# One transformer layer with three mixer branches and seven-product matrix multiplies

A Trainium2 kernel in Tile, and a series of changes to it. Each change is traced through the code, then its result is given.

The kernel normalises the input, runs the input projection, three sequence mixers, a gated merge, an output projection, and a gated feed-forward part with a down projection. Large products use a seven-product block scheme: `combos` or `blocks1` forms the moving operands into `big` groups, `prep` forms the weight sums, and `compute` accumulates hi/lo split matmuls in PSUM. `gemms` prepares two items ahead of the one it computes, and `after` hooks advance `combos` as products finish. Buffers are tagged slots (`raw`, `ws`, `sc`, `sh`, `sl`, `u`, `c`) that a tile takes at its first write and gives back after its last reader. Semaphores follow from the tracked reads and writes, so the main risk is a circle of tiles that wait for one another's slots.

## The inputs

The reference program's inputs, by name, type and shape:

~~~text
x: float32 [1, 1024, 1024]
norm_mix: float32 [1, 1024]
w_in: float32 [1, 1024, 12312]
b_gate: float32 [1, 3, 1024]
gla_w_lr: float32 [1, 16, 512]
gla_b_lr: float32 [1, 512]
gla_norm: float32 [1, 1024]
mlstm_conv_w: float32 [1, 4, 1024]
mlstm_conv_b: float32 [1, 1024]
mlstm_wq: float32 [1, 256, 4, 4]
mlstm_wk: float32 [1, 256, 4, 4]
mlstm_wv: float32 [1, 256, 4, 4]
mlstm_w_i: float32 [1, 3072, 4]
mlstm_b_i: float32 [1, 4]
mlstm_w_f: float32 [1, 3072, 4]
mlstm_b_f: float32 [1, 4]
mlstm_skip: float32 [1, 1024]
mlstm_norm: float32 [1, 1024]
fox_b_f: float32 [1, 8]
w_branch: float32 [1, 3, 1024, 1024]
w_out: float32 [1, 1024, 1024]
norm_ffn: float32 [1, 1024]
ffn_w_up: float32 [1, 1024, 5632]
ffn_conv_w: float32 [1, 3, 5632]
ffn_conv_b: float32 [1, 5632]
ffn_w_down: float32 [1, 2816, 1024]
norm_final: float32 [1024]
~~~

## The kernel

This version passes the check below. Parts that the changes do not touch are left out, as marked.

~~~python
from contextlib import ExitStack
import concourse.bass as bass
import concourse.tile as tile
from concourse import mybir
F32 = mybir.dt.float32
F32R = mybir.dt.float32r
BF16 = mybir.dt.bfloat16
I32 = mybir.dt.int32
AF = mybir.ActivationFunctionType
ALU = mybir.AluOpType
PSUM = bass.MemoryType.PSUM
P = 128
T = 1024
D = 1024
KT = 8
NFF = 22
EPS = 1e-6
BIG = 1e30
COLS = {}
_n = 0
for _name, _count in (
    ("nm", 8), ("nf", 8), ("bg", 24), ("blr", 4), ("gn", 8), ("cw", 32), ("cb", 8),
# ... lines 23 to 26 left out
NCOLS = _n
U_MX, U_MZ, U_GLA, U_FOX, U_GATE = 0, 8, 16, 40, 72
MAP_IN = {1: 0, 2: 1, 5: 2, 6: 3, 3: 4, 7: 5, 4: 6}
MAP_FF = {1: 3, 2: 4, 5: 0, 6: 1, 3: 2, 7: 5, 4: 6}
ORDER = (1, 5, 6, 2, 7, 3, 4)
ROUND = (1, 2, 5, 6, 3, 7, 4)
LAG = 1
ROLL_BR = (0, 1, 2, 3, 4)
ROLL_DN = (3, 4, 0, 1, 2, 5, 6)
DN_CHUNKS = (8, 8, 6)
class Job:
    def __init__(self, src1, src2, xc, post, name, nk=4, done=None, wide=False, acc=None, load=None, kept=None):
        self.src, self.xc, self.post, self.name, self.nk = (src1, src2), xc, post, name, nk
        self.done, self.wide, self.acc, self.load = done, wide, acc, load
        self.kept = kept
        self.raw, self.w, self.after = None, {}, {}
        self.second, self.held, self.inplace, self.sum1 = False, None, False, None
def products(jobs, lead=0, tail=0):
    yield from rounds(jobs[:lead])
    prev = None
    for j in jobs[lead:len(jobs) - tail]:
        yield j, 1
        yield j, 5
        if prev is not None:
            yield prev, 3
        yield j, 6
        if prev is not None:
            yield prev, 4
        yield j, 2
        yield j, 7
        prev = j
    if not tail:
        yield prev, 3
        yield prev, 4
        return
    last = list(rounds(jobs[len(jobs) - tail:]))
    yield last[0]
    yield prev, 3
    yield last[1]
    yield prev, 4
    yield from last[2:]
def rounds(jobs, ps=ROUND):
    for p in ps:
        for j in jobs:
            yield j, p
class Kern:
    def __init__(self, ctx, tc, a):
        self.ctx, self.tc, self.nc, self.a = ctx, tc, tc.nc, a
        self.written = set()
        self.const = ctx.enter_context(tc.tile_pool(name="const", bufs=1))
        self.dram = ctx.enter_context(tc.tile_pool(name="dram", bufs=1, space=bass.MemoryType.DRAM))
        self.psa = ctx.enter_context(tc.tile_pool(name="psa", bufs=4, space=PSUM))
        self.psg = ctx.enter_context(tc.tile_pool(name="psg", bufs=4, space=PSUM))
        self.big = ctx.enter_context(tc.tile_pool(name="big", bufs=1, reuse_waits="tile"))
        self.swp = ctx.enter_context(tc.tile_pool(name="swp", bufs=1, reuse_waits="tile"))
        self.raw2 = self.sums = None
    def setup(self):
        c, nc, a = self.const, self.nc, self.a
        cst = c.tile([P, 3, P], F32, name="cst")
        nc.sync.dma_start(out=cst, in_=a["consts"][:, 1:4, :])
        self.mposT, self.mneg, self.m01T = (cst[:, i, :] for i in range(3))
        self.cols = c.tile([P, NCOLS], F32, name="cols")
        nc.sync.dma_start(out=self.cols, in_=a["cols"])
        self.mhalf = c.tile([P, 16], F32, name="mhalf")
        nc.gpsimd.memset(self.mhalf, -0.5)
        self.ones = c.tile([P, P], F32, name="ones")
        nc.gpsimd.memset(self.ones, 1.0)
        self.hb = c.tile([P, 24], F32, name="hb")
        nc.vector.tensor_scalar(self.hb, self.col("bg", 0, 24), 0.5, None, op0=ALU.mult)
        self.hgn = c.tile([P, 8], F32, name="hgn")
        nc.vector.tensor_scalar(self.hgn, self.col("gn", 0, 8), 0.5, None, op0=ALU.mult)
        self.hsk = c.tile([P, 8], F32, name="hsk")
# ... lines 99 to 101 left out
        else:
            self.y_d = self.dram.tile([3, KT, P, T], F32, name="y_d")
        self.g_d = self.dram.tile([24, P, T], F32, name="g_d")
        for n, c in (("z_d", 8), ("gq_d", 4), ("gk_d", 4), ("r_d", 8), ("fq_d", 8), ("fk_d", 8), ("fo_d", 8),
                     ("xc_d", 8), ("gv_d", 8), ("fv_d", 8)):
            setattr(self, n, self.dram.tile([c, P, T], F32, name=n))
        self.qk_d = self.dram.tile([4, 8, P, 4, P], F32, name="qk_d")
        self.mv_d = self.dram.tile([4, P, 8, 258], F32, name="mv_d")
        self.x2_d = self.dram.tile([8, P, D], F32, name="x2_d")
        self.f_d = self.dram.tile([NFF, P, T], F32, name="f_d")
        self.glr_d = self.dram.tile([16, T], F32, name="glr_d")
        self.nf_d = self.dram.tile([8, T], F32, name="nf_d")
    def col(self, name, i, n=1, p0=0, p1=P):
        o = COLS[name] + i
        return self.cols[p0:p1, o:o + n]
    def pg(self):
        return self.psg.tile([P, 512], F32, tag="s", name="pg")
    def group(self, g, dt, name):
        return self.big.tile([P, 4, 2, 512] if dt is F32R else [P, 4, T], dt, tag=f"g{g}", name=name)
    def pa(self):
        return self.psa.tile([P, 512], F32, tag="a", name="pa")
    def mm(self, out, lhsT, rhs, start, stop, skip=False):
        self.nc.tensor.matmul(out, lhsT=lhsT, rhs=rhs, start=start, stop=stop, skip_group_check=skip)
    def tr(self, out, in_):
        k = in_.shape[0]
        self.nc.tensor.transpose(out=out, in_=in_, identity=self.ident[:k, :k])
    def split(self, src, hi, lo, eng=None):
        self.nc.scalar.copy(out=hi, in_=src)
        (eng or self.nc.vector).tensor_tensor(out=lo, in0=src, in1=hi.bitcast(F32), op=ALU.subtract)
    def rsqrt(self, out, ss, scale, tmp, n):
        nc = self.nc
        nc.vector.tensor_scalar(tmp, ss, scale, EPS, op0=ALU.mult, op1=ALU.add)
        nc.gpsimd.tensor_tensor(out=out, in0=tmp, in1=self.mhalf[:, :n], op=ALU.pow)
    def pair(self, u, xc, kinds, name, keys):
        w = self.a["w_in"]
        return Job(w[u], w[u + 1], xc, self.to_dram(kinds), name, done=lambda: self.written.update(keys))
    def stream(self, xc):
# ... lines 139 to 151 left out
        for h in range(4):
            def dst(m, h=h):
                if 2 * h + m not in self.xms:
                    self.xms[2 * h + m] = self.mp.tile([P, T], F32, tag="xm", name="xm", bufs=3)
                return self.xms[2 * h + m]
# ... lines 157 to 176 left out
    def norm(self, x, pool, vec):
        nc = self.nc
        junk = pool.tile([P, D], BF16, tag="xs", name="junk", bufs=4)
        sm = pool.tile([P, 3], F32, tag="sm", name="sm", bufs=4)
# ... lines 181 to 191 left out
    def turn4(self, xs, k):
        ps = self.pa()
        for i, x in enumerate(xs):
            self.tr(ps[:, i * P:(i + 1) * P], x[:, k * P:(k + 1) * P])
        return ps
    def blocks0(self, xs, pool, gain):
        nc = self.nc
        b = {}
        for n, k in enumerate((0, 4, 1, 5, 2, 6, 3, 7)):
            ps = self.turn4(xs, k)
            b[k] = pool.tile([P, 512], F32, tag=f"b{k}", name=f"b{k}")
# ... lines 203 to 208 left out
    def put(self, xc, n, i, src, base, eng=None):
        if n not in xc:
            xc[n] = {}
            xc["t", n] = self.group(base[n], F32R, f"x{n}")
        t = xc["t", n][:, i, :, :]
        self.split(src, t[:, 0, :], t[:, 1, :], eng)
        xc[n][i] = (t[:, 0, :], t[:, 1, :])
    def blocks1(self, xs, b, pool, gain, xc, base, qtile, ttile):
        nc = self.nc
        t1, b22 = [], []
        for i in range(4):
            ps = self.turn4(xs, i)
            t = ttile(i)
            nc.vector.scalar_tensor_tensor(out=t, in0=ps, scalar=self.col(gain, i), in1=b[i],
                                           op0=ALU.mult, op1=ALU.subtract)
            t1.append(t)
            self.put(xc, 5, i, t, base)
        yield
        for i in range(4):
            ps = self.turn4(xs, 4 + i)
            q = qtile(i)
            nc.scalar.activation(q, ps, AF.Copy, scale=self.col(gain, 4 + i))
            b22.append(q)
            nc.vector.tensor_tensor(out=t1[i], in0=q, in1=t1[i], op=ALU.subtract)
            self.put(xc, 6, i, t1[i], base)
        yield
        for i in range(4):
            self.put(xc, 3, i, b22[i], base)
        yield
        for i in range(4):
            nc.gpsimd.tensor_tensor(out=b[i], in0=t1[i], in1=b[i], op=ALU.subtract)
            self.put(xc, 7, i, b[i], base)
        yield
        for i in range(4):
            nc.gpsimd.tensor_tensor(out=b[4 + i], in0=b[4 + i], in1=t1[i], op=ALU.subtract)
            self.put(xc, 4, i, b[4 + i], base)
        yield
    def start(self, pool, xc, stream):
        xs = []
        def load(tt):
            x = pool.tile([P, D], F32, tag="x", name="x", bufs=4)
            self.nc.sync.dma_start(out=x, in_=self.a["x"][tt * P:(tt + 1) * P, :])
            return x
        xs = [load(0)]
        self.ident = self.const.tile([P, P], F32, name="ident")
# ... lines 254 to 268 left out
        for _ in self.blocks1(xs, b, pool, "nm", xc, MAP_IN,
                                           lambda i: pool.tile([P, 512], F32, tag=f"q{i}", name=f"b22_{i}"),
                                           lambda i: pool.tile([P, 512], F32, tag="xs", name="t1", bufs=4)):
            for _ in range(2):
                next(stream)
    def misc(self, pool, xc):
        nc = self.nc
        wm = pool.tile([P, 8, 40], F32, name="wm")
        nc.sync.dma_start(out=wm, in_=self.a["w_misc"])
        wh = pool.tile([P, 8, 40], F32R, name="wmh")
        wl = pool.tile([P, 8, 40], F32R, name="wml")
        self.split(wm, wh, wl)
        glr = pool.tile([16, T], F32, name="glr")
        z = pool.tile([8, T], F32, name="fxz")
        e = pool.tile([8, T], F32, name="fxe")
# ... lines 284 to 304 left out
    def log_sigmoid(self, out, z, e):
        nc = self.nc
        nc.scalar.activation(e, z, AF.Abs)
        nc.scalar.activation(e, e, AF.Exp, scale=-1.0)
        nc.scalar.activation(e, e, AF.Ln, bias=1.0)
        nc.vector.scalar_tensor_tensor(out=out, in0=z, scalar=0.0, in1=e, op0=ALU.min, op1=ALU.subtract)
    def mx_post(self, mp, gx, pre):
        nc, a = self.nc, self.a
        wif = mp.tile([P, 24, 8], F32, name="wif")
        nc.sync.dma_start(out=wif, in_=a["wif"])
        u = mp.tile([P, 8, 2, 8], F32, name="u")
        uh = mp.tile([P, 8, 40], F32R, name="uh")
        ul = mp.tile([P, 8, 40], F32R, name="ul")
        for t in (uh, ul):
            nc.gpsimd.memset(t.bitcast(F32), 0.0)
        for j in range(8):
            bt = mp.tile([P, 3, P], F32, tag="bt", name="bt", bufs=2)
# ... lines 322 to 330 left out
        for h in range(4):
            bd = mp.tile([P, 2, 2, P], F32, tag="th", name="bd")
            nc.sync.dma_start(out=bd, in_=a["bdqk"][h])
            bh = mp.tile([P, 2, 2, P], F32R, tag="bh", name="bh")
            bl = mp.tile([P, 2, 2, P], F32R, tag="bl", name="bl")
            self.split(bd, bh, bl)
            vst = mp.tile([P, 8, 258], F32, tag="vst", name="vst")
            nc.gpsimd.memset(vst[:, :, 256:258], 1.0)
            for jj in range(2):
# ... lines 340 to 343 left out
                bv = mp.tile([P, 136], F32, tag="bv", name="bv", bufs=2)
                nc.sync.dma_start(out=bv[:, 0:P], in_=a["bdv"][j])
                nc.vector.tensor_copy(out=bv[:, P:136], in_=u[:, j, 1, :])
                acc = mp.tile([P, T], F32, tag="acc", name="acc", bufs=2)
# ... lines 348 to 369 left out
                for hf in (1, 0):
                    sl = slice(hf * 512, hf * 512 + 512)
                    th = mp.tile([P, 512], F32, tag="th", name="th")
# ... lines 373 to 375 left out
                    ah = mp.tile([P, 512], F32R, tag="ah", name="ah", bufs=2)
                    al = mp.tile([P, 512], F32R, tag="al", name="al", bufs=2)
# ... lines 378 to 383 left out
                for hf, (ah, al) in zip((1, 0), halves):
                    for w in range(2):
# ... lines 386 to 388 left out
                        st = self.stp.tile([P, 512], F32, tag="st", name="qkst", bufs=4)
# ... lines 390 to 401 left out
    def mgate(self, mp, gx, pre, rcols, decb, mw_d):
        nc = self.nc
        gp = mp.tile([40, 512], F32, name="gp")
# ... lines 405 to 410 left out
        gt = mp.tile([P, 2, 8, 4], F32, name="gt")
# ... lines 412 to 420 left out
        r = mp.tile([32, 10, P], F32, name="r")
# ... lines 422 to 426 left out
        s = mp.tile([32, 8], F32, name="scol")
# ... lines 428 to 433 left out
        gm = mp.tile([1, 64], F32, name="gm")
        nc.vector.tensor_copy(out=gm, in_=ps[0:1, 0:64])
        ms = mp.tile([1, 36], F32, name="ms")
# ... lines 437 to 456 left out
        dg = mp.tile([32, 32], F32, name="dg")
# ... lines 458 to 468 left out
    def mlstm(self, pool, rcols, decb, mw_d):
        nc, a = self.nc, self.a
        N = 32
        qks, vas, mbs, qss, Pms, kws, nums = ({} for _ in range(7))
        state = [None]
        def split2(src, name, bufs, eng=None):
            hi = pool.tile(list(src.shape), F32R, tag=f"{name}h", name=f"{name}h", bufs=bufs)
            lo = pool.tile(list(src.shape), F32R, tag=f"{name}l", name=f"{name}l", bufs=bufs)
            self.split(src, hi, lo, eng)
            return hi, lo
        def load(g):
            h, c = divmod(g, 8)
            qks[g] = qk = pool.tile([P, 4, P], F32, tag="qk", name="qk", bufs=2)
            nc.sync.dma_start(out=qk, in_=self.qk_d[h, c])
            mw = pool.tile([P, 2, P], F32, tag="mw", name="mw", bufs=3)
            nc.sync.dma_start(out=mw, in_=mw_d[c, h].partition_broadcast(P))
            va = pool.tile([P, 258], F32, tag="va", name="va", bufs=3)
# ... lines 486 to 491 left out
        def scale(g):
            c = g % 8
            vas[g] = split2(vas[g], "va", 2, nc.gpsimd)
            if c:
                qs = pool.tile([P, 2, P], F32, tag="qs", name="qs", bufs=1)
# ... lines 497 to 499 left out
        def local(g):
# ... lines 501 to 505 left out
            if c < 7:
                for kc in range(2):
                    self.tr(ps[:, 256 + kc * P:256 + (kc + 1) * P], qk[:, 2 + kc, :])
                kh = pool.tile([P, 256], F32R, tag="kh", name="kh", bufs=2)
                kl = pool.tile([P, 256], F32R, tag="kl", name="kl", bufs=2)
# ... lines 511 to 515 left out
            Pm = pool.tile([P, P], F32, tag="Pm", name="Pm", bufs=2)
# ... lines 517 to 519 left out
        def carry(g):
# ... lines 521 to 533 left out
            if c < 7:
                kh, kl = kws.pop(g)
                Cn = pool.tile([P, 2, 258], F32, tag="C", name="C", bufs=2)
# ... lines 537 to 549 left out
            if c % 4 == 0:
                nums[g // 4] = pool.tile([P, 4, 258], F32, tag="num", name="num", bufs=2)
            nc.scalar.copy(out=nums[g // 4][:, c % 4, 0:257], in_=pi[:, 0:257])
        def finish(hh):
            h, hf = divmod(hh, 2)
            num = nums.pop(hh)
            sm = pool.tile([P, 4, 4], F32, tag="sm", name="sm", bufs=2)
# ... lines 557 to 562 left out
            junk = pool.tile([P, 256], BF16, tag="junk", name="junk")
# ... lines 564 to 573 left out
            for kc in range(2):
                j = 2 * h + kc
                self.need(("z", j))
                xr = pool.tile([P, 512], F32, tag="xr", name="xr")
                nc.sync.dma_start(out=xr, in_=self.xc_d[j][:, sl])
                zs = pool.tile([P, 512], F32, tag="zs", name="zs")
# ... lines 580 to 611 left out
    def tick(self, side):
        for g in list(side):
            if next(g, self) is self:
                side.remove(g)
    def need(self, key):
        assert key in self.written, key
    def gla(self, pool):
        nc, a = self.nc, self.a
        att = [pool.tile([P, P], F32, name=f"att{i}") for i in range(2)]
# ... lines 621 to 623 left out
        N = 32
        halves, vs, os_, kms, qxs, kss, kts, ats = ({} for _ in range(8))
        S = pool.tile([P, 256], F32, name="S")
        state = [None]
        def split2(src, name, bufs, eng=None):
            hi = pool.tile(list(src.shape), F32R, tag=f"{name}h", name=f"{name}h", bufs=bufs)
            lo = pool.tile(list(src.shape), F32R, tag=f"{name}l", name=f"{name}l", bufs=bufs)
            self.split(src, hi, lo, eng)
            return hi, lo
        def prologue(hh):
            h, hf = divmod(hh, 2)
            sl = slice(hf * 512, hf * 512 + 512)
            z = pool.tile([P, 512], F32, tag="z", name="z", bufs=2)
            e1 = pool.tile([P, 512], F32, tag="e1", name="e1", bufs=2)
            gw = pool.tile([16, 640], F32, tag="gw", name="gw")
# ... lines 639 to 653 left out
            dec = pool.tile([P, 4, 2], F32, tag="dec", name="dec", bufs=2)
            nc.vector.tensor_copy(out=dec, in_=e1.rearrange("p (c g t) -> p c g t", g=2, t=64)[:, :, :, 63])
            d12 = pool.tile([P, 4], F32, tag="d12", name="d12", bufs=2)
            nc.vector.tensor_tensor(out=d12, in0=dec[:, :, 0], in1=dec[:, :, 1], op=ALU.mult)
            yield
            x = pool.tile([P, 512], F32, tag="rs", name="gq", bufs=3)
# ... lines 660 to 662 left out
            x = pool.tile([P, 512], F32, tag="rs", name="gk", bufs=3)
# ... lines 664 to 668 left out
        def values(hh):
            h, q = divmod(hh, 2)
            vs[hh] = [[pool.tile([P, 2, 256], F32R, tag=f"v{w}", name=f"v{w}", bufs=3) for w in "hl"] for _ in range(2)]
            for i in range(2):
                self.need(("gv", 2 * h + i))
                vr = pool.tile([P, 512], F32, tag="rs", name="vr", bufs=3)
# ... lines 675 to 683 left out
        def prep(g):
# ... lines 685 to 688 left out
            kms[g] = km = pool.tile([P, P], F32, tag="km", name="km", bufs=2)
            nc.gpsimd.tensor_scalar(km[:, 0:64], ki[:, t0], dec[:, c, 0:1], None, op0=ALU.mult)
            nc.gpsimd.tensor_copy(out=km[:, 64:128], in_=ki[:, t1])
            if g % 8:
                qx = pool.tile([P, P], F32, tag="qx", name="qx", bufs=2)
# ... lines 694 to 696 left out
            if g % 8 < 7:
                kss[g] = ks = pool.tile([P, P], F32, tag="ks", name="ks", bufs=2)
# ... lines 699 to 711 left out
        def carry(g):
# ... lines 713 to 735 left out
            o = pool.tile([P, 256], F32, tag="o", name="o", bufs=6)
            os_.setdefault(g // 4, []).append(o)
            nc.scalar.copy(out=o, in_=po)
        def finish(hh):
            h, hf = divmod(hh, 2)
            o = os_.pop(hh)
            sm = pool.tile([P, 3, 4], F32, tag="sm", name="sm", bufs=2)
            junk = pool.tile([P, 256], BF16, tag="km", name="junk", bufs=2)
# ... lines 744 to 750 left out
            for kc in range(2):
                j = 2 * h + kc
                rs = pool.tile([P, 512], F32, tag="rs", name="rs", bufs=3)
# ... lines 754 to 794 left out
    def fox(self, pool):
# ... lines 796 to 798 left out
        def load_k(h):
            self.need(("fk", h))
            nf = pool.tile([P, T], F32, tag="nf", name="nf")
            nc.sync.dma_start(out=nf, in_=self.nf_d[h, :].partition_broadcast(P))
            kh = pool.tile([P, T], F32R, tag="kh", name="kh")
            kl = pool.tile([P, T], F32R, tag="kl", name="kl")
            for hf in range(2):
                sl = slice(512 * hf, 512 * hf + 512)
                x = pool.tile([P, 512], F32, tag="fin", name="fin")
# ... lines 808 to 810 left out
        def load_v(h):
            self.need(("fv", h))
            xs = []
            for q in range(2):
                x = pool.tile([P, 512], F32, tag="fin", name="fv", bufs=1)
# ... lines 816 to 818 left out
            vh = pool.tile([P, 8, P], F32R, tag="vh", name="vh")
            vl = pool.tile([P, 8, P], F32R, tag="vl", name="vl")
# ... lines 821 to 828 left out
        def load_q(u):
            h, p = u
            self.need(("fq", h))
            x = pool.tile([P, 256], F32, tag="qin", name="qin")
            nc.sync.dma_start(out=x, in_=self.fq_d[h][:, 256 * p:256 * p + 256])
            qh = pool.tile([P, 256], F32R, tag="qh", name="qh", bufs=2)
            ql = pool.tile([P, 256], F32R, tag="ql", name="ql", bufs=2)
# ... lines 836 to 839 left out
        def probs(u, g):
# ... lines 841 to 847 left out
            nfm = pool.tile([P, P], F32, tag="nfm", name="nfm")
            nc.gpsimd.tensor_tensor(out=nfm, in0=nf[:, ts_], in1=self.mneg, op=ALU.add)
            W = 1024 if p % 2 else 768
            L = pool.tile([P, W], F32, tag=f"L{p % 2}", name="L", bufs=2)
            sm = pool.tile([P, 8], F32, tag="smx", name="smx", bufs=4)
# ... lines 853 to 879 left out
        def turn(u, c):
            h, p = u
            hi = pool.tile([P, 2, 256], F32R, tag="pth", name="pth", bufs=2)
            lo = pool.tile([P, 2, 256], F32R, tag="ptl", name="ptl", bufs=2)
# ... lines 884 to 897 left out
        def mix(u, c):
# ... lines 899 to 909 left out
            if c == p:
                tq = slice(p * 256, p * 256 + 256)
                og = pool.tile([P, 256], F32, tag="og", name="og")
# ... lines 913 to 951 left out
    def combos(self, n, block, xc, base, order, ytile, ttile, engs):
        nc = self.nc
        ts = [None] * n
        due = []
        def load(kh, i, hf):
            t = ytile()
            nc.sync.dma_start(out=t, in_=block(kh, i, hf))
            return t
        for p in order:
            for i in range(n):
                if p == 1:
                    src = load(0, i, 0)
                elif p == 2:
                    src = load(1, i, 0)
                elif p == 3:
                    src = load(1, i, 1)
                elif p == 5:
                    b = load(0, i, 0)
                    src = ts[i] = ttile(i)
                    nc.sync.dma_start(out=src, in_=block(0, i, 1))
                    engs[p].tensor_tensor(out=src, in0=src, in1=b, op=ALU.subtract)
                elif p == 6:
                    b = load(1, i, 1)
                    src = ts[i]
                    engs[p].tensor_tensor(out=src, in0=b, in1=src, op=ALU.subtract)
                elif p == 7:
                    src = load(0, i, 0)
                    engs[p].tensor_tensor(out=src, in0=ts[i], in1=src, op=ALU.subtract)
                else:
                    src = load(1, i, 0)
                    engs[p].tensor_tensor(out=src, in0=src, in1=ts[i], op=ALU.subtract)
                due.append((p, i, src))
                if len(due) > LAG:
                    q, m, t = due.pop(0)
                    self.put(xc, q, m, t, base)
                yield
        while due:
            q, m, t = due.pop(0)
            self.put(xc, q, m, t, base)
    def merge_job(self, env, n, b, p, xc):
        nc, a = self.nc, self.a
        def post(m, hf, x, y):
            pool, mg = env["late"], env["mg"]
            j = 2 * p + m
            sl = slice(512 * (1 - hf), 512 * (1 - hf) + 512)
            th = pool.tile([P, 512], F32, tag="gth", name="gth", bufs=2)
            nc.sync.dma_start(out=th, in_=self.g_d[8 * b + j][:, sl])
            if y is not None:
                t = x if (m, hf) == (1, 1) else y
                nc.vector.tensor_tensor(out=t, in0=x, in1=y, op=ALU.add)
                x = t
            o = mg[j // 4][:, j % 4, sl]
            nc.vector.scalar_tensor_tensor(out=th if n else o, in0=th, scalar=1.0, in1=x, op0=ALU.add, op1=ALU.mult)
            if n:
                nc.gpsimd.tensor_tensor(out=o, in0=o, in1=th, op=ALU.add)
        def kept(nm):
            return env["late"].tile([P, 512], F32, tag="s5", name=nm, bufs=4) if nm == "s5" else None
        return Job(a["w_br"][8 * b + 2 * p], a["w_br"][8 * b + 2 * p + 1], xc, post, "br", wide=True, kept=kept)
    def out_job(self, env, p, xc, rows, done):
        nc = self.nc
        def load(job):
            mg = env["mg"]
            for i in range(2):
                rows[2 * p + i] = r = self.raw_tile(job, "x2")
                nc.sync.dma_start(out=r, in_=self.a["x"][(2 * p + i) * P:(2 * p + i + 1) * P, :])
            return [mg[kh][:, :, (2 * p + i) * P:(2 * p + i + 1) * P] for i in range(2) for kh in range(2)]
        def acc(m, hf, b):
            o = rows[2 * p + m][:, 512 * hf:512 * hf + 512]
            nc.vector.scalar_tensor_tensor(out=o, in0=b, scalar=0.5, in1=o, op0=ALU.mult, op1=ALU.add)
        return Job(None, None, xc, None, "wo", wide=True, acc=acc, load=load, done=lambda: done(p))
    def wsplit(self, a, nm):
        hi = self.swp.tile([P, 512], F32R, tag="sh", name=f"{nm}h", bufs=4)
        lo = self.swp.tile([P, 512], F32R, tag="sl", name=f"{nm}l", bufs=4)
        self.split(a, self.like(hi, a), self.like(lo, a))
        return hi, lo
    def like(self, t, a):
        if len(a.shape) == 2:
            return t[:, 0:a.shape[1]]
        return t[:, 0:a.shape[1] * a.shape[2]].rearrange("p (j t) -> p j t", t=a.shape[2])
    def prod(self, bank, w, x, start, nk):
        wh, wl = w
        n = nk
        for k in range(n):
            ks = slice(k * P, (k + 1) * P)
            xh, xl = x[k]
            self.mm(bank, wh[:, ks], xh, start and k == 0, False, True)
            self.mm(bank, wh[:, ks], xl, False, False, True)
            self.mm(bank, wl[:, ks], xh, False, k == n - 1, True)
    def raw_tile(self, job, name):
        if job.second:
            return self.raw2.tile([P, T], F32, tag="raw2", name=name, bufs=4)
        return self.swp.tile([P, T], F32, tag="raw", name=name, bufs=4)
    def load_w(self, job):
        if job.load is not None:
            job.raw = job.load(job)
            return
        H = P * job.nk
        raw = []
        for src in job.src:
            r = self.raw_tile(job, f"{job.name}_raw")
            self.nc.sync.dma_start(out=r[:, 0:2 * H] if len(src.shape) == 2 else
                                   r[:, 0:2 * H].rearrange("p (j t) -> p j t", t=P), in_=src)
            raw.append(r)
        job.raw = [raw[i][:, H * k:H * k + H] for i in range(2) for k in range(2)]
    def prep(self, job, p):
        a11, a12, a21, a22 = job.raw
        def comb(t, a, b, op, nm):
            if t is None:
                if job.held is not None:
                    t = job.held(nm)
                else:
                    t = self.swp.tile([P, 512], F32, tag="ws", name=nm, bufs=3)
                t = self.like(t, a11)
            self.nc.gpsimd.tensor_tensor(out=t, in0=a, in1=b, op=op)
            return t
        place = job.sum1 if job.inplace and p != 5 else None
        if p == 1:
            src = a11
# ... lines 1070 to 1082 left out
    def compute(self, job, p):
        nc, post, acc = self.nc, job.post, job.acc
        x = job.xc[p]
        def bank():
            return self.pa() if job.wide else self.pg()
        def keep(b, nm):
            t = job.kept(nm) if job.kept is not None else None
            if t is None:
                t = self.swp.tile([P, 512], F32, tag="sc", name=nm, bufs=4)
            nc.scalar.copy(out=t, in_=b)
            return t
        if p == 1:
            job.x = self.pg()
        elif p == 5:
            job.z = bank()
        elif p == 2:
            job.y = bank()
        b = {1: "x", 6: "x", 7: "x", 4: "x", 5: "z", 3: "z", 2: "y"}[p]
        b = getattr(job, b)
        self.prod(b, job.w.pop(p), x, p in (1, 5, 2), job.nk)
        if acc is not None:
            if p == 1 or p == 2:
                acc(0, 0, b)
# ... lines 1106 to 1127 left out
        for f in job.after.get(p, ()):
            f()
    def gemms(self, seq):
        due = []
        while True:
            while len(due) <= AHEAD:
                nxt = next(seq, None)
                if nxt is None:
                    break
                job, p = nxt
                if job.raw is None:
                    self.load_w(job)
                self.prep(job, p)
                due.append(nxt)
            if not due:
                return
            self.compute(*due.pop(0))
            yield
    def to_tiles(self, outs):
        nc = self.nc
        def post(m, hf, x, y):
            dst = outs(m)[:, 512 * hf:512 * hf + 512]
            if y is None:
                nc.scalar.copy(out=dst, in_=x)
            else:
                nc.vector.tensor_tensor(out=dst, in0=x, in1=y, op=ALU.add)
        return post
    def to_dram(self, kinds):
        nc, st = self.nc, self.stp
        def post(m, hf, x, y):
            kind, dst, arg = kinds[m]
            sl = slice(512 * hf, 512 * hf + 512)
            t = st.tile([P, 512], F32, tag="st", name="st", bufs=4)
            src = x
            if y is not None:
                nc.vector.tensor_tensor(out=t, in0=x, in1=y, op=ALU.add)
                src = t
            if kind == "raw":
                if y is None:
                    nc.scalar.copy(out=t, in_=x)
            elif kind == "tanh":
                if arg is None:
                    nc.scalar.activation(t, src, AF.Tanh, scale=0.5)
                else:
                    nc.scalar.activation(t, src, AF.Tanh, scale=0.5, bias=arg)
            elif kind == "silu":
                th = t if y is None else x if (m, hf) == (1, 1) else y
                nc.scalar.activation(th, src, AF.Tanh, scale=0.5)
                nc.vector.scalar_tensor_tensor(out=t, in0=th, scalar=1.0, in1=src, op0=ALU.add, op1=ALU.mult)
            nc.sync.dma_start(out=dst[:, sl], in_=t)
        return post
    def row_norm(self, pool, x, tt):
        nc = self.nc
        sm = pool.tile([P, 3], F32, tag="sm", name="sm", bufs=4)
        junk = pool.tile([P, D], BF16, tag="junk", name="junk", bufs=1)
        nc.sync.dma_start(out=self.x2_d[tt], in_=x)
        nc.scalar.activation(junk, x, AF.Square, accum_out=sm[:, 0:1])
        self.rsqrt(sm[:, 2:3], sm[:, 0:1], 1.0 / D, sm[:, 1:2], 1)
        nc.vector.tensor_scalar(x, x, sm[:, 2:3], None, op0=ALU.mult)
    def ffn_jobs(self, xc, tiles, bg):
        nc, a = self.nc, self.a
        def act(j, pool, ua, ug):
            cs = []
            for u, m in ((ua, j), (ug, NFF + j)):
                c = pool().tile([P, T], F32, tag="c", name="c", bufs=3)
                nc.scalar.activation(c, u, AF.Identity, scale=self.col("fw", 88 + m), bias=self.col("fb", m))
                yield
                for tap in range(2):
# ... lines 1196 to 1198 left out
                    yield
                cs.append(c)
            ca, cg = cs
            th = pool().tile([P, T], F32, tag="fth", name="fth", bufs=1)
            nc.scalar.activation(th, cg, AF.Tanh, scale=0.5)
            yield
            nc.vector.scalar_tensor_tensor(out=cg, in0=th, scalar=1.0, in1=cg, op0=ALU.add, op1=ALU.mult)
            yield
            nc.vector.scalar_tensor_tensor(out=ca, in0=cg, scalar=0.5, in1=ca, op0=ALU.mult, op1=ALU.mult)
            nc.sync.dma_start(out=self.f_d[j], in_=ca)
            yield
        for j in range(NFF):
            us = {}
            def dst(m, j=j, us=us):
                if m not in us:
                    us[m] = tiles(j, m)
                return us[m]
            def done(j=j, us=us):
                bg.append(act(j, lambda: tiles.pool, us[0], us[1]))
            yield Job(a["w_up"][j], a["w_up"][NFF + j], xc, self.to_tiles(dst), "up", done=done, wide=True)
    def down_job(self, p, k0, nk, acc, wait, xc):
        nc = self.nc
        def add(m, hf, b):
            def run():
                o = acc[2 * p + m][:, 512 * hf:512 * hf + 512]
                nc.vector.tensor_tensor(out=o, in0=o, in1=b, op=ALU.add)
            if 2 * p + m in acc:
                run()
            else:
                assert hf == 0 and m == 0
                wait.append(run)
        src = [self.f_d[k0:k0 + nk, :, (2 * p + m) * P:(2 * p + m + 1) * P].rearrange("j p t -> p j t")
               for m in range(2)]
        return Job(src[0], src[1], xc, None, "dn", nk=nk // 2, wide=True, acc=add)
    def finish(self, pool, x, tt, nfin):
        nc = self.nc
        junk = self.swp.tile([P, D], BF16, tag="ws", name="junk", bufs=3)
        sm = pool.tile([P, 3], F32, tag="fsm", name="fsm", bufs=3)
        nc.scalar.activation(junk, x, AF.Square, accum_out=sm[:, 0:1])
        self.rsqrt(sm[:, 2:3], sm[:, 0:1], 1.0 / D, sm[:, 1:2], 1)
        nc.vector.scalar_tensor_tensor(out=x, in0=x, scalar=sm[:, 2:3], in1=nfin, op0=ALU.mult, op1=ALU.mult)
        nc.sync.dma_start(out=self.a["out"][tt * P:(tt + 1) * P, :], in_=x)
LEADS = 2
PRO = 1
RATE = 4
MLX = 3
NX = 110
AHEAD = 2
TAIL = 2
def body(tc, stop=None, **a):
    def pool(name, side=None, **kw):
        return tc.tile_pool(name=name, bufs=1, side=side, reuse_waits="tile", **kw)
    def after(job, p, f):
        job.after.setdefault(p, []).append(f)
    with ExitStack() as ctx:
        k = Kern(ctx, tc, a)
        nc = k.nc
        stage = ctx.enter_context(ExitStack())
        right = ctx.enter_context(ExitStack())
        left = ctx.enter_context(ExitStack())
        cmb = ctx.enter_context(ExitStack())
        order = (1, 0, 2)
        xc = {}
        env = {}
        rows = {}
        V, G = nc.vector, nc.gpsimd
        def ytile():
            return env["cmb"].tile([P, 512], F32, tag="yb", name="yb", bufs=4)
        def ttile(i):
            return env["cmb"].tile([P, 512], F32, tag=f"T{i}", name="T")
        def wide(jobs):
            for p, j in enumerate(jobs):
                j.second, j.inplace = p > 1, True
            return jobs
        def branch_blocks(b):
            return lambda kh, i, hf: k.y_d[b, 4 * kh + i][:, 512 * (1 - hf):512 * (1 - hf) + 512]
        def dn_blocks(k0, nk):
            return lambda kh, i, hf: a["w_dn"][k0 + kh * (nk // 2) + i][:, 512 * hf:512 * hf + 512]
        def out_blocks(kh, i, hf):
            return a["w_out"][4 * kh + i][:, 512 * hf:512 * hf + 512]
        ready = []
        def sequence():
            ins = list(k.stream(xc))
            gemm = []
            for n, b in enumerate(order):
                x = {}
                jobs = wide([k.merge_job(env, n, b, p, x) for p in range(4)])
                gemm.append((jobs, list(rounds(jobs)), x, branch_blocks(b), {5: V, 6: V, 7: V, 4: V} if n else {5: G, 6: G, 7: G, 4: G}))
            x = {}
            jobs = wide([k.out_job(env, p, x, rows, ready.append) for p in range(4)])
            seq = [(jobs[i], p) for h in ((0, 1), (2, 3)) for p in (1, 2) for i in h]
            seq += list(rounds(jobs, (5, 6)))
            seq += list(rounds(jobs[0:2], (3, 7, 4))) + list(rounds(jobs[2:4], (3, 7, 4)))
            gemm.append((jobs, seq, x, out_blocks, {5: G, 6: G, 7: G, 4: G}))
            bases, m = [], 0
            for _ in gemm:
                bases.append({p: ROLL_BR[(m + i) % 5] for i, p in enumerate(ROUND)})
                m += 7
            def pieces():
                for (jobs, seq, x, blocks, engs), base in zip(gemm, bases):
                    yield from k.combos(4, blocks, x, base, ROUND, ytile, ttile, engs)
            gen = pieces()
            made = [0]
            def more(free):
                for _ in range(2 if "cmb" in env else 0):
                    if made[0] < 4 * free + LAG and next(gen, gen) is not gen:
                        made[0] += 1
            for n, (job, p) in enumerate(rounds(ins[-TAIL:])):
                after(job, p, lambda n=n: more(min(5, (n + 1) // TAIL)))
            for m, g in enumerate(gemm):
                for n, (job, p) in enumerate(g[1]):
                    left = [q for _, q in g[1][n + 1:]]
                    whole = [q in left for q in ROUND + (left[0] if left else 0,)].index(bool(left))
                    after(job, p, lambda f=5 + 7 * m + (whole if left else 7): more(f))
            yield from products(ins, LEADS, TAIL)
            yield None, 0
            for jobs, seq, x, blocks, engs in gemm:
                for j in jobs:
                    j.held = lambda nm: env["wide"].tile([P, 512], F32, tag="S", name=nm, bufs=4)
                yield from seq
        def live(seq):
            for job, p in seq:
                if job is not None:
                    yield job, p
        with ExitStack() as top:
            k.stp = stage.enter_context(pool("stp", side="right"))
            stream = k.gemms(live(sequence()))
            with pool("start") as sp:
# ... lines 1327 to 1329 left out
            rcols = rp.tile([P, 3, 32], F32, name="rcols")
            decb = rp.tile([P, 32], F32, name="decb")
            mw_d = k.dram.tile([8, 4, 2, P], F32, name="mw_d")
            gx = rp.tile([P, 8, 8], F32, name="gx")
# ... lines 1334 to 1370 left out
        class Tiles:
            pool = None
            def __call__(self, j, m):
                if m == 0 and j < LEADS:
                    return lp.tile([P, T], F32, name=f"ua{j}")
                return self.pool.tile([P, T], F32, tag="u", name="u", bufs=4)
        tiles = Tiles()
        chunks, k0 = [], 0
        for nk in DN_CHUNKS:
            chunks.append((k0, nk))
            k0 += nk
        acc, wait, dn = {}, [], {}
        def acc_row(p, i):
            acc[i] = p.tile([P, D], F32, name=f"acc{i}")
            nc.sync.dma_start(out=acc[i], in_=k.x2_d[i])
        def ffn():
            jobs = list(k.ffn_jobs(xc, tiles, bg))
            seqs, parts = [], []
            for c, (k0, nk) in enumerate(chunks):
                last = c == len(chunks) - 1
                x = {}
                ds = [k.down_job(p, k0, nk, acc, wait, x) for p in range(4)]
                ps = ORDER if last else ROUND
                base = {p: ROLL_DN[i] for i, p in enumerate(ps)}
                parts.append(k.combos(nk // 2, dn_blocks(k0, nk), x, base, ps,
                                      lambda: k.swp.tile([P, 512], F32, tag="ws", name="yb", bufs=3),
                                      lambda i: dn["right"].tile([P, 512], F32, tag=f"T{i}", name="T"),
                                      {5: G, 6: G, 7: G, 4: G}))
                if last:
                    for p, j in enumerate(ds):
                        j.second = p % 2 == 1
                        j.done = lambda p=p: dn["done"].extend((2 * p, 2 * p + 1))
                    seqs.append((ds, list(products(ds))))
                else:
                    wide(ds)
                    seqs.append((ds, list(rounds(ds))))
            def pieces():
                for g in parts:
                    yield from g
            gen = pieces()
            made = [0]
            per = [nk // 2 for _, nk in chunks for _ in range(7)]
            def more(free):
                for _ in range(2):
                    if made[0] < sum(per[:free]) + LAG and next(gen, gen) is not gen:
                        made[0] += 1
            for n, (job, p) in enumerate(rounds(jobs[-TAIL:])):
                after(job, p, lambda n=n: more((n + 1) // TAIL))
            for n, (job, p) in enumerate(q for ds, seq in seqs[:-1] for q in seq):
                after(job, p, lambda n=n: more(7 + (n + 1) // 4))
            for job, p in seqs[-1][1]:
                after(job, p, lambda: more(99))
            yield from products(jobs, LEADS, TAIL)
            for ds, seq in seqs:
                for j in ds:
                    j.held = lambda nm: k.swp.tile([P, 512], F32, tag="sc", name=nm, bufs=4)
                yield from seq
        ff = k.gemms(ffn())
        for _ in range(12):
            next(stream)
        cmb.close()
        with pool("oh", side="right") as hp:
            while len(ready) < 2:
                next(stream)
            for tt in range(4):
                k.row_norm(hp, rows[tt], tt)
            next(stream)
            b = k.blocks0([rows[tt] for tt in range(4)], hp, "nf")
            next(stream)
            for p in (1, 2):
                for i in range(4):
# ... lines 1442 to 1444 left out
            for tt in range(4, 8):
                k.row_norm(hp, rows[tt], tt)
            for _ in range(2 * LEADS):
                next(ff)
            for n, _ in enumerate(k.blocks1([rows[tt] for tt in range(4, 8)], b, hp, "nf", xc, MAP_FF,
                               lambda i: hp.tile([P, 512], F32, tag=f"q{i}", name="b22"),
                               lambda i: env["wide"].tile([P, 512], F32, tag="S", name="t1", bufs=4))):
                for _ in range(LEADS if n < 3 else 0):
                    next(ff)
        left.close()
        stream = ff
        def background():
            for g in list(bg):
                if next(g, bg) is bg:
                    bg.remove(g)
                    counts[0] += 1
        counts = [0]
        with pool("ffn") as fp:
            tiles.pool = fp
            while counts[0] < NFF:
                if counts[0] == LEADS and lp is not None:
                    right.close()
                    lp = None
                    k.raw2 = right.enter_context(pool("dnr", side="right"))
                    dn["right"] = k.raw2
                    acc_row(k.raw2, 0)
                next(stream)
                for _ in range(4 if counts[0] + len(bg) == NFF else 1):
                    background()
        with pool("dn2") as ep:
            dn["done"] = []
            nfin = ep.tile([P, D], F32, name="nfin")
            for i in (2, 4, 6, 1, 3, 5, 7):
                acc_row(ep, i)
            for f in wait:
                f()
            nc.sync.dma_start(out=nfin, in_=a["norm_final"].partition_broadcast(P))
            for _ in stream:
                if dn["done"]:
                    i = dn["done"].pop(0)
                    k.finish(ep, acc[i], i, nfin)
            for i in dn["done"]:
                k.finish(ep, acc[i], i, nfin)
class Lazy:
    def __init__(self, make):
        self.make, self.gen = make, None
    def __next__(self):
        if self.gen is None:
            self.gen = self.make()
        return next(self.gen)
# ... lines 1495 to 1498 left out
    def kmajor(w, kt):
        return w.reshape(kt, P, w.shape[1]).transpose(1, 0, 2).reshape(P, kt * w.shape[1])
    win = g["w_in"][0]
    units = []
    def fm(c0):
        units.append(kmajor(win[:, c0:c0 + P], 8))
# ... lines 1505 to 1530 left out
    def put(name, v, i=0):
        v = v.reshape(-1, P)
        cols[:, COLS[name] + i:COLS[name] + i + v.shape[0]] = v.T
# ... lines 1534 to 1558 left out
    def bd(w):
        o = np.zeros((8, P, P), f)
        w = w[0].reshape(8, 32, 4, 4)
        for b in range(32):
            o[:, 4 * b:4 * b + 4, 4 * b:4 * b + 4] = w[:, b]
        return o
# ... lines 1565 to 1574 left out
def kernel(**inputs):
# ... lines 1576 to 1580 left out
    for name, v in layout(inputs).items():
        v = np.ascontiguousarray(v)
        arrays[f"in_{name}"] = v
        args[name] = nc.dram_tensor(f"in_{name}", v.shape, mybir.dt.from_np(v.dtype), kind="ExternalInput").ap()
    args["out"] = nc.dram_tensor("out_0", (T, D), F32, kind="ExternalOutput").ap()
# ... lines 1586 to 1590 left out
~~~

## The check

Each version is built for the chip and then run in the instruction-level simulator with its race detector on. The run must end, and the outputs must be finite and agree with the reference within bounds. A version can fail by a data race (a PSUM bank conflict among them), a semaphore race, a deadlock, NaN or inf, wrong values, a read of memory that it has not written, or a refusal by the build. The simulator fills memory that was never written with NaN and refuses most reads of bytes that still belong to an earlier tile. Tile gives a tile its slot at its first write; tiles of one tag take their slots in the order in which the code first writes them, while other ready work may be reordered; a deadlock over slots is found when the kernel is built.

## Change 1, to the kernel above

~~~diff
--- before.py
+++ after.py
@@ -1199,10 +1199,9 @@
                     yield
                 cs.append(c)
             ca, cg = cs
-            th = pool().tile([P, T], F32, tag="fth", name="fth", bufs=1)
-            nc.scalar.activation(th, cg, AF.Tanh, scale=0.5)
-            yield
-            nc.vector.scalar_tensor_tensor(out=cg, in0=th, scalar=1.0, in1=cg, op0=ALU.add, op1=ALU.mult)
+            nc.scalar.activation(ug, cg, AF.Tanh, scale=0.5)
+            yield
+            nc.vector.scalar_tensor_tensor(out=cg, in0=ug, scalar=1.0, in1=cg, op0=ALU.add, op1=ALU.mult)
             yield
             nc.vector.scalar_tensor_tensor(out=ca, in0=cg, scalar=0.5, in1=ca, op0=ALU.mult, op1=ALU.mult)
             nc.sync.dma_start(out=self.f_d[j], in_=ca)
~~~

The change drops the `fth` tile in `act` and writes the tanh of `cg` into `ug`, from which the next multiply then reads it. Two things are to be checked: whether the four slots of tag `u` still free in time for later up jobs with `ug` held until that multiply, and whether every read of `ug` as conv input precedes the tanh that overwrites it.

`tiles` takes the up jobs' outputs from tag `u`, `bufs=4`, two per job except that the leads put `ua` in `lp`. `ug` was last read in the tap loop; now `scalar_tensor_tensor(out=cg, in0=ug, ...)` reads it last. Between the loop and that multiply no tile is allocated: `ca` and `cg` already hold their `c` slots, and the tanh touches only `cg` and `ug`. When job j+2 waits for the slot of job j's `ug`, the release now needs one more ScalarE and one more VectorE instruction, whose operands all belong to job j. Nothing of job j+2 feeds them, and `act` keeps its nine yields, so its pacing is unchanged.

`for u, m in ((ua, j), (ug, NFF + j))` runs both convolutions up to `cs.append(c)` before `ca, cg = cs`. `act` is one generator, so every conv read of `ug` is written ahead of the tanh. The tracked write-after-read makes ScalarE wait for those readers, and the multiply waits for the tanh by a read-after-write. Both tiles are `[P, T]` `F32`, so the tanh fits `ug` exactly.

Verdict: it passes the check.

Result: the version passed the check.

## Change 2, to the kernel above

~~~diff
--- before.py
+++ after.py
@@ -1058,7 +1058,7 @@
         def comb(t, a, b, op, nm):
             if t is None:
                 if job.held is not None:
-                    t = job.held(nm)
+                    t = job.held.tile([P, 512], F32, tag="S", name=nm, bufs=4)
                 else:
                     t = self.swp.tile([P, 512], F32, tag="ws", name=nm, bufs=3)
                 t = self.like(t, a11)
@@ -1314,7 +1314,7 @@
             yield None, 0
             for jobs, seq, x, blocks, engs in gemm:
                 for j in jobs:
-                    j.held = lambda nm: env["wide"].tile([P, 512], F32, tag="S", name=nm, bufs=4)
+                    j.held = env["wide"]
                 yield from seq
         def live(seq):
             for job, p in seq:
@@ -1394,7 +1394,7 @@
                 base = {p: ROLL_DN[i] for i, p in enumerate(ps)}
                 parts.append(k.combos(nk // 2, dn_blocks(k0, nk), x, base, ps,
                                       lambda: k.swp.tile([P, 512], F32, tag="ws", name="yb", bufs=3),
-                                      lambda i: dn["right"].tile([P, 512], F32, tag=f"T{i}", name="T"),
+                                      lambda i: k.swp.tile([P, 512], F32, tag="sc", name="T", bufs=4),
                                       {5: G, 6: G, 7: G, 4: G}))
                 if last:
                     for p, j in enumerate(ds):
@@ -1422,9 +1422,10 @@
                 after(job, p, lambda: more(99))
             yield from products(jobs, LEADS, TAIL)
             for ds, seq in seqs:
-                for j in ds:
-                    j.held = lambda nm: k.swp.tile([P, 512], F32, tag="sc", name=nm, bufs=4)
-                yield from seq
+                for job, p in seq:
+                    if p not in (1, 2):
+                        job.held = dn["pool"]
+                    yield job, p
         ff = k.gemms(ffn())
         for _ in range(12):
             next(stream)
@@ -1466,15 +1467,16 @@
                     right.close()
                     lp = None
                     k.raw2 = right.enter_context(pool("dnr", side="right"))
-                    dn["right"] = k.raw2
-                    acc_row(k.raw2, 0)
+                    for i in (0, 2, 4):
+                        acc_row(k.raw2, i)
                 next(stream)
                 for _ in range(4 if counts[0] + len(bg) == NFF else 1):
                     background()
         with pool("dn2") as ep:
+            dn["pool"] = ep
             dn["done"] = []
             nfin = ep.tile([P, D], F32, name="nfin")
-            for i in (2, 4, 6, 1, 3, 5, 7):
+            for i in (6, 1, 3, 5, 7):
                 acc_row(ep, i)
             for f in wait:
                 f()
~~~

The change makes `job.held` a pool, takes the down jobs' sums from `dn2` and the `T` tiles from `swp` tag `sc`, and moves `acc` rows 2 and 4 into `dnr`. Two things are to be checked: whether `T` and the last up jobs' `keep` tiles can share four `sc` slots without a cycle, and whether `env["wide"]` and `dn["pool"]` are set when `gemms`, running ahead, reads them.

Up jobs have `held` None, so `comb` takes their sums from `ws`, three slots, while `keep` uses `sc`, four. Call the last two up jobs A and B. `more` reaches element 9 of `combos`, the first `T`, after (A, 5), and elements 10 and 11 after (B, 5). Each job has by then copied product 5 to `sc`, because `job.z` goes on to take product 3; product 7's quadrant reads the copy. Two copies and two `T` tiles fill `sc`, and the third `T` waits.

Its `b` keeps a `ws` slot until the subtraction into that `T`. The product-6 sums of A and B hold the other two until product 3's sums read them. A's product-3 sum, prepared next, finds no slot, and product 7's sum stands behind it in `ws`. So neither copy is released. The first two `T` tiles live through `p == 4`. The circle is closed.

`dn["pool"]` is set with four down items pulled; the ninth reads it first. `env["wide"]` serves tag `S`, outside this circle.

Verdict: it deadlocks.

Result: the version deadlocked.

~~~text
DeadlockException: Deadlock detected!
Tile dn_raw_22669 (needed by I-22670, InstDMACopy from kernel.py::1052) is waiting for a slot of tag 'raw2' of pool 'dnr' (bufs=4); all of that tag's slots are held by dn_raw_21973, dn_raw_21975, dn_raw_22015, dn_raw_22017.
Tile dn_raw_21897 (needed by I-21898, InstDMACopy from kernel.py::1052) is waiting for a slot of tag 'raw' of pool 'swp' (bufs=4); all of that tag's slots are held by up_raw_21439, up_raw_21441, up_raw_21486, up_raw_21488.
Tile T_21710 (needed by I-21711, InstDMACopy from kernel.py::971) is waiting for a slot of tag 'sc' of pool 'swp' (bufs=4); all of that tag's slots are held by T_21672, T_21702, s5_21664, s5_21698.
[cut]
~~~

## Change 3, to the kernel above

~~~diff
--- before.py
+++ after.py
@@ -1447,7 +1447,7 @@
             for _ in range(2 * LEADS):
                 next(ff)
             for n, _ in enumerate(k.blocks1([rows[tt] for tt in range(4, 8)], b, hp, "nf", xc, MAP_FF,
-                               lambda i: hp.tile([P, 512], F32, tag=f"q{i}", name="b22"),
+                               lambda i: k.swp.tile([P, 512], F32, tag="sc", name="b22", bufs=4),
                                lambda i: env["wide"].tile([P, 512], F32, tag="S", name="t1", bufs=4))):
                 for _ in range(LEADS if n < 3 else 0):
                     next(ff)
~~~

The change takes the four `b22` tiles of the second `blocks1` from `swp` tag `sc` in place of the `hp` tags `q0` to `q3`. Two things are to be checked: whether `sc` tiles that `keep` took earlier for the lead up jobs are released without needing work behind `b22`, and whether any `keep` issued before the last read of `b22` can wait for its slot without blocking that read.

`sc` has four slots. The `2 * LEADS` calls compute products 1 and 2 of the lead jobs; copies made there serve quadrant (0, 0), which goes to `ua` in `lp`, a tile with its own slot, so they are released. After the first yield of `blocks1` come both products 5. Their copies stay until product 7, whose `xc[7]` is formed behind `b22`. Two slots are pinned and two remain. `b22` 0 and 1 take them; each is read by its `t1` subtraction and by `self.put(xc, 3, i, b22[i], base)`, which need no other `b22`. Ready work may pass a waiting write, so these puts free the slots for `b22` 2 and 3.

The leads' products 6 are the only products computed between the allocation of `b22` and the puts into `xc[3]`. A `keep` there stands behind all four `b22` in `sc`. The puts into `xc[3]` read no product 6. The transposes precede product 6 in the code, and product 6 adds to `job.x`, a `psg` bank held since product 1. That wait therefore blocks no `b22` read, and after the third stage `sc` belongs to `keep` alone for the rest of the up jobs.

Verdict: it passes the check.

Result: the version passed the check.

## Change 4, on top of change 3

~~~diff
--- before.py
+++ after.py
@@ -988,6 +988,7 @@
         while due:
             q, m, t = due.pop(0)
             self.put(xc, q, m, t, base)
+            yield
     def merge_job(self, env, n, b, p, xc):
         nc, a = self.nc, self.a
         def post(m, hf, x, y):
@@ -1028,9 +1029,9 @@
         if len(a.shape) == 2:
             return t[:, 0:a.shape[1]]
         return t[:, 0:a.shape[1] * a.shape[2]].rearrange("p (j t) -> p j t", t=a.shape[2])
-    def prod(self, bank, w, x, start, nk):
+    def prod(self, bank, w, x, start):
         wh, wl = w
-        n = nk
+        n = len(x)
         for k in range(n):
             ks = slice(k * P, (k + 1) * P)
             xh, xl = x[k]
@@ -1058,7 +1059,7 @@
         def comb(t, a, b, op, nm):
             if t is None:
                 if job.held is not None:
-                    t = job.held(nm)
+                    t = job.held.tile([P, 512], F32, tag="S", name=nm, bufs=4)
                 else:
                     t = self.swp.tile([P, 512], F32, tag="ws", name=nm, bufs=3)
                 t = self.like(t, a11)
@@ -1099,7 +1100,7 @@
             job.y = bank()
         b = {1: "x", 6: "x", 7: "x", 4: "x", 5: "z", 3: "z", 2: "y"}[p]
         b = getattr(job, b)
-        self.prod(b, job.w.pop(p), x, p in (1, 5, 2), job.nk)
+        self.prod(b, job.w.pop(p), x, p in (1, 5, 2))
         if acc is not None:
             if p == 1 or p == 2:
                 acc(0, 0, b)
@@ -1250,6 +1251,9 @@
         return tc.tile_pool(name=name, bufs=1, side=side, reuse_waits="tile", **kw)
     def after(job, p, f):
         job.after.setdefault(p, []).append(f)
+    def steps(gen, n):
+        for _ in range(n):
+            next(gen, None)
     with ExitStack() as ctx:
         k = Kern(ctx, tc, a)
         nc = k.nc
@@ -1298,23 +1302,21 @@
                 for (jobs, seq, x, blocks, engs), base in zip(gemm, bases):
                     yield from k.combos(4, blocks, x, base, ROUND, ytile, ttile, engs)
             gen = pieces()
-            made = [0]
-            def more(free):
-                for _ in range(2 if "cmb" in env else 0):
-                    if made[0] < 4 * free + LAG and next(gen, gen) is not gen:
-                        made[0] += 1
-            for n, (job, p) in enumerate(rounds(ins[-TAIL:])):
-                after(job, p, lambda n=n: more(min(5, (n + 1) // TAIL)))
-            for m, g in enumerate(gemm):
-                for n, (job, p) in enumerate(g[1]):
-                    left = [q for _, q in g[1][n + 1:]]
-                    whole = [q in left for q in ROUND + (left[0] if left else 0,)].index(bool(left))
-                    after(job, p, lambda f=5 + 7 * m + (whole if left else 7): more(f))
+            owed = [0]
+            calls = []
+            def one():
+                calls.append(1)
+                owed[0] += 2 if len(calls) % 8 == 0 else 1
+                for _ in range(min(2, owed[0]) if "cmb" in env else 0):
+                    next(gen, None)
+                    owed[0] -= 1
+            for job, p in list(rounds(ins[-TAIL:]))[TAIL - 1:] + [q for g in gemm for q in g[1]]:
+                after(job, p, one)
             yield from products(ins, LEADS, TAIL)
             yield None, 0
             for jobs, seq, x, blocks, engs in gemm:
                 for j in jobs:
-                    j.held = lambda nm: env["wide"].tile([P, 512], F32, tag="S", name=nm, bufs=4)
+                    j.held = env["wide"]
                 yield from seq
         def live(seq):
             for job, p in seq:
@@ -1394,7 +1396,7 @@
                 base = {p: ROLL_DN[i] for i, p in enumerate(ps)}
                 parts.append(k.combos(nk // 2, dn_blocks(k0, nk), x, base, ps,
                                       lambda: k.swp.tile([P, 512], F32, tag="ws", name="yb", bufs=3),
-                                      lambda i: dn["right"].tile([P, 512], F32, tag=f"T{i}", name="T"),
+                                      lambda i: k.swp.tile([P, 512], F32, tag="sc", name="T", bufs=4),
                                       {5: G, 6: G, 7: G, 4: G}))
                 if last:
                     for p, j in enumerate(ds):
@@ -1408,23 +1410,14 @@
                 for g in parts:
                     yield from g
             gen = pieces()
-            made = [0]
-            per = [nk // 2 for _, nk in chunks for _ in range(7)]
-            def more(free):
-                for _ in range(2):
-                    if made[0] < sum(per[:free]) + LAG and next(gen, gen) is not gen:
-                        made[0] += 1
-            for n, (job, p) in enumerate(rounds(jobs[-TAIL:])):
-                after(job, p, lambda n=n: more((n + 1) // TAIL))
-            for n, (job, p) in enumerate(q for ds, seq in seqs[:-1] for q in seq):
-                after(job, p, lambda n=n: more(7 + (n + 1) // 4))
-            for job, p in seqs[-1][1]:
-                after(job, p, lambda: more(99))
+            for job, p in list(rounds(jobs[-TAIL:]))[TAIL - 1:] + [q for ds, seq in seqs for q in seq]:
+                after(job, p, lambda: steps(gen, 1))
             yield from products(jobs, LEADS, TAIL)
             for ds, seq in seqs:
-                for j in ds:
-                    j.held = lambda nm: k.swp.tile([P, 512], F32, tag="sc", name=nm, bufs=4)
-                yield from seq
+                for job, p in seq:
+                    if p not in (1, 2):
+                        job.held = dn["pool"]
+                    yield job, p
         ff = k.gemms(ffn())
         for _ in range(12):
             next(stream)
@@ -1466,15 +1459,16 @@
                     right.close()
                     lp = None
                     k.raw2 = right.enter_context(pool("dnr", side="right"))
-                    dn["right"] = k.raw2
-                    acc_row(k.raw2, 0)
+                    for i in (0, 2, 4):
+                        acc_row(k.raw2, i)
                 next(stream)
                 for _ in range(4 if counts[0] + len(bg) == NFF else 1):
                     background()
         with pool("dn2") as ep:
+            dn["pool"] = ep
             dn["done"] = []
             nfin = ep.tile([P, D], F32, name="nfin")
-            for i in (2, 4, 6, 1, 3, 5, 7):
+            for i in (6, 1, 3, 5, 7):
                 acc_row(ep, i)
             for f in wait:
                 f()
~~~

The change paces `combos` by fixed steps per product, lets `prod` loop over `len(x)`, makes `job.held` a pool, and moves `T` to `sc` and two `acc` rows to `dnr`. Two things are to be checked: whether `xc[p]` holds all `job.nk` blocks whenever `compute` reaches it, the last down chunk included, and whether `T` and the last up jobs' `keep` tiles can share four `sc` slots.

With `LAG` 1 a block is put one step after it is made, and the new `yield` adds a step per chunk: 29, 29 and 22 steps for `DN_CHUNKS`. The last up jobs give 13 steps, then each down product one. Before item m of the last chunk, counted from 0, 13 + 56 + m steps have run; less 58, that is 11 + m, so 10 + m blocks are put. In `ORDER`, `xc[7]` is whole at 15 blocks, `xc[3]` at 18, `xc[4]` at 21. `products(ds)` issues the first job's products 7, 3 and 4 as items 4, 7 and 9, with 14, 17 and 19 blocks put. `n = len(x)` therefore multiplies 2, 2 and 1 of 3 blocks without complaint. The missing terms belong to the first down job, which writes output row tiles 0 and 1.

The `T` tiles come at steps 9 to 12, the first after the last up job's product 3. Preparation two items ahead has by then written product 7's sums. The second `T` follows a product 7 that frees a `keep` copy, so four `sc` slots suffice. The values are wrong.

Verdict: it gives wrong values.

Result: the version gave wrong values.

~~~text
output 0 (1, 1024, 1024): relative error 2.137e-01 (under 2e-2 is asked for); farthest at (0, 178, 292): -9.826595306396484 for 61.74834060668945
~~~

## Change 5, to the kernel above

~~~diff
--- before.py
+++ after.py
@@ -1394,7 +1394,7 @@
                 base = {p: ROLL_DN[i] for i, p in enumerate(ps)}
                 parts.append(k.combos(nk // 2, dn_blocks(k0, nk), x, base, ps,
                                       lambda: k.swp.tile([P, 512], F32, tag="ws", name="yb", bufs=3),
-                                      lambda i: dn["right"].tile([P, 512], F32, tag=f"T{i}", name="T"),
+                                      lambda i: k.swp.tile([P, 512], F32, tag="sc", name="T", bufs=4),
                                       {5: G, 6: G, 7: G, 4: G}))
                 if last:
                     for p, j in enumerate(ds):
~~~

The change takes the `T` tiles of the down projection's `combos` from `swp` tag `sc`, with four slots, in place of their own tags in `dn["right"]`. Two things are to be checked: whether one chunk's `job.held` sums release their `sc` slots without needing work behind the next chunk's `T` tiles, and whether `keep` in the last up jobs can get `sc` slots while the first `T` tiles live.

`wide(ds)` gives each down job one `sc` sum, reused in place. When chunk 0's first job computes product 5, three jobs' sums are written; `more(9)` then takes element 37, the next chunk's first `T`, the fourth slot. The fourth job's sum waits. That `T` is put to `g0`, which the fourth job's product 5 still reads, and the first sum's next split takes `sh` behind the fourth job's. This is one circle, but the last up jobs are written earlier and stop first.

There, with jobs A and B, `combos` reaches its first `T` after (A, 5), and the second and third after (B, 5). Two `keep` copies of product 5, read at product 7, plus two `T` tiles that live through `p == 4` fill `sc`. The third `T` waits, so its `b` keeps a `ws` slot. The product-6 sums of A and B hold the other two until product 3's sums read them. A's product-3 sum gets no slot, product 7's sum queues behind it, and the copies are never freed. The build deadlocks.

Verdict: it deadlocks.

Result: the version deadlocked.

~~~text
DeadlockException: Deadlock detected!
Tile dn_raw_22669 (needed by I-22670, InstDMACopy from kernel.py::1052) is waiting for a slot of tag 'raw2' of pool 'dnr' (bufs=4); all of that tag's slots are held by dn_raw_21969, dn_raw_21971, dn_raw_22011, dn_raw_22013.
Tile dn_raw_21893 (needed by I-21894, InstDMACopy from kernel.py::1052) is waiting for a slot of tag 'raw' of pool 'swp' (bufs=4); all of that tag's slots are held by up_raw_21435, up_raw_21437, up_raw_21482, up_raw_21484.
Tile T_21706 (needed by I-21707, InstDMACopy from kernel.py::971) is waiting for a slot of tag 'sc' of pool 'swp' (bufs=4); all of that tag's slots are held by T_21668, T_21698, s5_21660, s5_21694.
[cut]
~~~
